# A change to a kernel

A Trainium2 kernel in raw Bass for eight cores. Each change is traced through the code before it is run; then its result is given, and at the end why.

## The inputs

From the reference program:

~~~python
D_MODEL = 1024
BATCH = 16
SEQ = 2048
DEPTH = 1
EPS = 1e-6
POOL_WINDOWS = (2, 4, 8, 16)
N_POOL_GROUPS = len(POOL_WINDOWS)
POOL_WIDTH = D_MODEL // 2
POOL_GC = POOL_WIDTH // N_POOL_GROUPS
HEAD_DIM = 64
N_Q_HEADS = (D_MODEL // 2) // HEAD_DIM
N_KV_HEADS = 2
GROUP = N_Q_HEADS // N_KV_HEADS
ATTN_WIDTH = N_Q_HEADS * HEAD_DIM
KV_WIDTH = N_KV_HEADS * HEAD_DIM
WINDOW = 128
BLOCK = 128
NEG_INF = -1e30
ROPE_THETA = 500000.0
ROT_DIM = HEAD_DIM // 4
N_BRANCHES = 2
GATE_WIDTH = N_BRANCHES * D_MODEL
IN_SPLITS = (POOL_WIDTH, POOL_WIDTH + ATTN_WIDTH, POOL_WIDTH + ATTN_WIDTH + KV_WIDTH,
             POOL_WIDTH + ATTN_WIDTH + 2 * KV_WIDTH)
IN_WIDTH = POOL_WIDTH + ATTN_WIDTH + 2 * KV_WIDTH + GATE_WIDTH
D_FF = 4 * D_MODEL
def setup_inputs(seed: int = 0) -> dict:
    key = jax.random.key(seed)
    ks = jax.random.split(key, 16)
    nrm = jax.random.normal
    f32 = jnp.float32
    def gain(k):
        return 1.0 + 0.1 * nrm(k, (DEPTH, D_MODEL), f32)
    return {
        "x": nrm(ks[0], (BATCH, SEQ, D_MODEL), f32),
        "g_mix_pre": gain(ks[1]),
        "w_in": nrm(ks[2], (DEPTH, D_MODEL, IN_WIDTH), f32) * D_MODEL ** -0.5,
        "b_in": 0.02 * nrm(ks[3], (DEPTH, IN_WIDTH), f32),
        "w_pool": nrm(ks[4], (DEPTH, N_POOL_GROUPS, POOL_GC, POOL_GC), f32) * POOL_GC ** -0.5,
        "pool_scale": 1.0 + 0.1 * nrm(ks[5], (DEPTH, POOL_WIDTH), f32),
        "attn_sinks": 0.5 * nrm(ks[6], (DEPTH, N_Q_HEADS), f32),
        "w_branch_pool": nrm(ks[7], (DEPTH, POOL_WIDTH, D_MODEL), f32) * POOL_WIDTH ** -0.5,
        "w_branch_attn": nrm(ks[8], (DEPTH, ATTN_WIDTH, D_MODEL), f32) * ATTN_WIDTH ** -0.5,
        "w_out": nrm(ks[9], (DEPTH, D_MODEL, D_MODEL), f32) * D_MODEL ** -0.5,
        "g_mix_post": gain(ks[10]),
        "g_mlp_pre": gain(ks[11]),
        "w_up": nrm(ks[12], (DEPTH, D_MODEL, D_FF), f32) * D_MODEL ** -0.5,
        "w_down": nrm(ks[13], (DEPTH, D_FF, D_MODEL), f32) * D_FF ** -0.5,
        "g_mlp_post": gain(ks[14]),
    }
~~~

## The kernel

This version passes the check below. Parts that the changes do not touch are left out, as marked.

~~~python
import contextlib
import numpy as np
import concourse.bass as bass
import concourse.mybir as mybir
from concourse.bass_utils import run_bass_kernel_spmd
F32 = mybir.dt.float32
BF16 = mybir.dt.bfloat16
I32 = mybir.dt.int32
AF = mybir.ActivationFunctionType
ALU = mybir.AluOpType
AX = mybir.AxisListType
NCORES = 8
# ... lines 13 to 16 left out
T = 512
NT = TOK_PER_CORE // T
LAST = NT - 1
EPS = 1e-6
ROPE_THETA = 500000.0
MAGIC = 12582912.0
# ... lines 23 to 30 stand in the diff
        self.known = known
        self.seen = {}
        self.value = {}
        self.sem = {}
    def inc(self, sem, *key, by=1):
        self.value[sem] = self.value.get(sem, 0) + by
        self.seen[(sem,) + key] = (sem, self.value[sem])
        return self.sem[sem], by
    def same(self, sem, *key, as_):
        self.seen[(sem,) + key] = self.seen[as_]
    def ge(self, sem, *key):
        name, value = self.known[(sem,) + key] if self.known is not None else ("c_dve", 1)
        return self.sem[name], value
def build_once(known):
    nc = bass.Bass("TRN2", target_bir_lowering=False, dynamic_dma_scratch_size=4096)
    es = contextlib.ExitStack()
    ev = Events(known)
    inc, same, ge = ev.inc, ev.same, ev.ge
# ... lines 49 to 52 left out
    w_u = din("w_u", [128, 8, 512])
    w_mix = din("w_mix", [8, 128, 3072])
    w_pool = din("w_pool", [128, 4, 128])
    w_out = din("w_out", [128, 8, 1024])
    w_up = din("w_up", [32, 128, 1024])
    w_down = din("w_down", [32, 128, 1024])
# ... lines 59 to 69 left out
    s_wup = scratch("s_wup", [32, 128, 1024], BF16)
    s_wdn = scratch("s_wdn", [32, 128, 1024], BF16)
# ... lines 72 to 83 left out
    def sb(name, shape, dt):
        t = at(name, shape, dt, place[0])
        place[0] = (end[0] + 31) // 32 * 32
        return t
    zone_up = place[0]
    wqkv = sb("wqkv", [128, 8, 768], BF16)
    wu = sb("wu", [128, 8, 512], BF16)
    xin = sb("xin", [128, 2, 1024], F32)
    htok = sb("htok", [128, 2, 1024], BF16)
    up = sb("up", [128, 4, 528], F32)
    ptmp = sb("ptmp", [128, 2, 528], F32)
# ... lines 95 to 101 stand in the diff
    vb = sb("vb", [128, 8, 128], BF16)
    place[0] = zone_up + 65536
    zone_mix = place[0]
    wmix = sb("wmix", [128, 8, 3072], BF16)
    zone_dn = zone_mix + 32768
    hT = sb("hT", [128, 3, 8, 512], BF16)
    wout = sb("wout", [128, 8, 1024], BF16)
# ... lines 109 to 131 left out
    maskp_i = sb("maskp_i", [128, 128], I32)
    maskc = sb("maskc", [128, 128], BF16)
    maskp = sb("maskp", [128, 128], BF16)
    wpool = sb("wpool", [128, 4, 128], BF16)
# ... lines 136 to 144 stand in the diff
    tmpc = sb("tmpc", [128, 16], F32)
    wup = at("wup", [128, 32, 8, 128], BF16, zone_up)
# ... lines 147 to 162 left out
    pa = es.enter_context(nc.psum_tensor("pa", [128, 1024], F32))
    pb = es.enter_context(nc.psum_tensor("pb", [128, 1024], F32))
    ps = es.enter_context(nc.psum_tensor("ps", [128, 2, 2, 256], F32))
    pt = es.enter_context(nc.psum_tensor("pt", [128, 512], F32))
    pv = es.enter_context(nc.psum_tensor("pv", [128, 512], F32))
    ps_bank = [ps[:, n, :, :].rearrange("p a b -> p (a b)") for n in range(2)]
# ... lines 169 to 171 left out
    pt16 = bank16(6)
    ps_alt = pa[:, :].rearrange("p (k g n) -> p k g n", k=2, g=2)
    tmpn = gt[:].rearrange("p a b n -> p a (b n)")
    diffs = (diff_even, diff_odd)
    wpoolf = gt[:, 0, 0, :].rearrange("p (g c) -> p g c", g=4)
# ... lines 177 to 183 stand in the diff
        ev.sem[name] = es.enter_context(nc.semaphore("d_" + name))
    PRE, POST, MLP, FF = range(4)
# ... lines 186 to 198 stand in the diff
        r0 = n * T + b * 128
        return slice(r0, r0 + 128)
    def x_buffer(n, b):
        return xres[:, b % 2, :] if n < 2 and b >= 2 else xin[:, b % 2, :]
    def x_loaded(n, b):
# ... lines 204 to 212 stand in the diff
        return 0 if t < LAST - 1 or (b + LAST - t) % 2 == 0 else 2
    def sync_program(sp):
        def const(out, in_, sem, key=""):
            with nc.allow_non_contiguous_dma(reason="small constant load"):
                sp.dma_start(out=out, in_=in_).then_inc(*inc(sem, key, by=16))
        def load_x(n, b):
# ... lines 219 to 222 left out
            sp.dma_start(out=x_buffer(n, b), in_=x_d[rows(n, b), :]).then_inc(*inc(x_loaded(n, b), n, b, by=16))
        def norm_out(n, b):
            sp.wait_ge(*ge("h", n, b))
            sp.dma_start(out=h_d[rows(n, b), :], in_=htok[:, b % 2, :]).then_inc(*inc("hst%d" % (b % 2), n, b, by=16))
            if n > 1 and n * 4 + b + 2 < NT * 4:
                load_x(*divmod(n * 4 + b + 2, 4))
        def norm_back(n, b):
            sp.wait_ge(*ge("hst%d" % (b % 2), n, b))
            if n >= 3 and b == 0:
                sp.wait_ge(*ge("ga_mm", n - 3, 7))
            s = n % 3
            sp.dma_start_transpose(out=hT[:, s, :, b * 128:(b + 1) * 128], in_=h_d[rows(n, b), :]).then_inc(
                *inc("ht%d" % (s * 4 + b), n, b, by=16))
        def load_res(t, b):
            if t > 0 or b >= 2:
                before = divmod(t * 4 + b - 2, 4)
                sp.wait_ge(*ge("xs%d" % (b % 2), *before))
                sp.wait_ge(*ge("h2", *before))
            else:
                sp.wait_ge(*ge("h", 1, 2 + b))
            sp.dma_start(out=xres[:, b % 2, :], in_=x_d[rows(t, b), :]).then_inc(*inc("rl%d" % (b % 2), t, b, by=16))
        def store_x1(t, b):
            sp.wait_ge(*ge("x1", t, b))
            sp.dma_start(out=x1_d[rows(t, b), :], in_=xres[:, b % 2, :]).then_inc(*inc("xs%d" % (b % 2), t, b, by=16))
        def store_h2(t, b):
# ... lines 248 to 258 stand in the diff
            for b in range(4):
                sp.wait_ge(*ge("hs%d" % (b % 2), t, b))
                sp.dma_start_transpose(out=h2T[:, t % 2, :, b * 128:(b + 1) * 128], in_=h2_d[rows(t, b), :]).then_inc(
                    *inc("h2t%d" % ((t % 2) * 4 + b), t, by=16))
# ... lines 263 to 270 left out
        const(sink8[:], attn_sinks.partition_broadcast(128), "c_small")
        for b in range(4):
            load_x(1, b)
        for b in range(4):
            norm_out(1, b)
# ... lines 276 to 279 left out
            norm_back(1, b)
        const(gpost[:], g_mix_post.partition_broadcast(128), "c_gains", "post")
        const(gpre2[:], g_mlp_pre.partition_broadcast(128), "c_gains")
        for t in range(-1, NT):
# ... lines 284 to 287 left out
            if t == LAST:
                sp.wait_ge(*ge("pv_mm", LAST, 7))
                sp.wait_ge(*ge("diff", LAST, 3))
# ... lines 291 to 294 left out
                load_h2T(0)
            if t >= 1:
# ... lines 297 to 302 stand in the diff
            if t >= 1:
                store_h2(t - 1, 3)
                load_res(t, 1)
            if t == LAST:
                sp.wait_ge(*ge("ba_mm", LAST, 7))
# ... lines 308 to 318 stand in the diff
                if 0 <= t < LAST and b >= 2:
                    store_h2(t, b - 2)
# ... lines 321 to 327 left out
        sp.wait_ge(*ge("mixn", LAST, 3))
        sp.dma_start(out=gpost2[:], in_=g_mlp_post.partition_broadcast(128)).then_inc(*inc("gpost2", by=16))
        def load_xb(t, b):
# ... lines 331 to 333 left out
            elif n < 2:
                sp.wait_ge(*ge("xs%d" % n, LAST, 2 + n))
                sp.wait_ge(*ge("h2", LAST, 2 + n))
# ... lines 337 to 341 left out
            sp.dma_start(out=xb[:, n % 3, :], in_=x1_d[rows(t, b), :]).then_inc(*inc("xb%d" % (n % 3), t, b, by=16))
        for n in range(3):
            load_xb(0, n)
        for t in range(NT):
# ... lines 346 to 349 left out
            for b in range(4):
                n = t * 4 + b
                sp.wait_ge(*ge("y", t, b))
                sp.dma_start(out=y_d[rows(t, b), :], in_=xb[:, n % 3, :]).then_inc(*inc("ys%d" % (n % 3), n, by=16))
# ... lines 354 to 357 left out
    def tensor_program(pe):
# ... lines 359 to 363 left out
        def qkv(n, b):
            take(2, "qkvp", n, b, 2)
            take(3, "qkvp", n, b, 2)
            pe.wait_ge(*(ge("hTc", n, b) if n == 0 else ge("ht%d" % (n % 3 * 4 + b), n, b)))
# ... lines 368 to 381 left out
        def qk_transposes(n, b):
            take(6, "qkev", n, b, 1)
            pe.wait_ge(*ge("rope", n, b, 3))
            pe.wait_ge(*ge("qkvp", n, b, 2))
# ... lines 386 to 388 left out
        def pool_in(n, c):
            take(in_bank(n, c), "u", n, c)
            if c == 0:
                for b in range(1, 4):
                    pe.wait_ge(*(ge("hTc", n, b) if n == 0 else ge("ht%d" % (n % 3 * 4 + b), n, b)))
                if n == 0:
                    pe.wait_ge(*ge("w_u"))
            for k in range(8):
                m = pe.matmul(bank[in_bank(n, c)], lhsT=wu[:, k, c * 128:(c + 1) * 128], rhs=hT[:, n % 3, k, :], start=k == 0, stop=k == 7)
            m.then_inc(*inc("u_mm", n, c))
        def fuse(fo):
            take(0, "fused", fo)
            if fo == 0:
                pe.wait_ge(*ge("c_dve", "wpool"))
            for g in range(4):
                m = pe.matmul(bank[0][:, g * 128:(g + 1) * 128], lhsT=wpool[:, g, :],
                              rhs=wmix[:, fo, 2048 + g * 128:2048 + (g + 1) * 128], start=True, stop=True)
            m.then_inc(*inc("fuse_mm", fo))
        def scores(a, hs):
            tb, h = divmod(hs, 2)
            gb = block(a, hs)
# ... lines 410 to 426 stand in the diff
        def prob_transposes(a, hs):
            take(6, "ptm", a, hs, 1)
            pe.wait_ge(*ge("pn", a, hs))
            for j in range(4):
                m = pe.transpose(pt16[:, j, :], pn[:, j, :], ident[:])
            m.then_inc(*inc("pt_mm", a, hs))
        def values(a, hs):
            h = hs % 2
            gb = block(a, hs)
            take(7, "yat", a, hs)
            pe.wait_ge(*ge("ptm", a, hs, 1))
            parts = ([(ptp, (gb - 1) % 8)] if gb > 0 else []) + [(ptc, gb % 8)]
            for n, (probs, ks) in enumerate(parts):
                for kv in range(2):
                    r0 = kv * 64
                    m = pe.matmul(pv[r0:r0 + 64, h * 256:(h + 1) * 256], lhsT=vb[:, ks, r0:r0 + 64],
                                  rhs=probs[:, 2 * kv:2 * kv + 2, :].rearrange("p j q -> p (j q)"),
                                  start=n == 0, stop=n == len(parts) - 1, tile_position=(0, r0))
                    if n == len(parts) - 1:
                        m.then_inc(*inc("pv_mm", a, hs) if kv == 1 else inc("pv_mm", a, hs, 0))
        def gate(t, fo, i):
            name = ("gp", "ga")[i]
            take(2 + i, name, t, fo)
            if t == 0 and i == 0:
                pe.wait_ge(*ge("w_mix%d" % fo))
            for k in range(8):
                c0 = (k * 2 + i) * 128
                m = pe.matmul(bank[2 + i], lhsT=wmix[:, fo, c0:c0 + 128], rhs=hT[:, t % 3, k, :], start=k == 0, stop=k == 7)
            m.then_inc(*inc(name + "_mm", t, fo))
        def branch(t, fo, i):
            name = ("bp_mm", "ba_mm")[i]
            take(i, "t12", t, fo, i)
            if fo == 0 and i == 0:
                pe.wait_ge(*ge("diff", t, 3))
            if t == 0 and i == 0:
                pe.wait_ge(*ge("fused", fo))
            if fo == 0 and i == 1:
                pe.wait_ge(*ge("yat", t, 7))
            for c in range(4):
                c0 = 2048 + (i * 4 + c) * 128
# ... lines 467 to 469 left out
        def mix_out(t, b):
# ... lines 471 to 474 left out
            if t == 0 and b == 0:
                pe.wait_ge(*ge("w_out"))
# ... lines 477 to 483 left out
        pe.wait_ge(*ge("c_dve", "ident"))
# ... lines 485 to 530 left out
        for t in range(NT):
            for b in range(4):
                pe.wait_ge(*ge("h2t%d" % ((t % 2) * 4 + b), t))
            for j in range(32):
# ... lines 535 to 537 left out
                if t == 0 and j % 4 == 0:
                    pe.wait_ge(*ge("wl%d" % (j // 4)))
# ... lines 540 to 542 left out
            for b in range(4):
# ... lines 544 to 547 left out
                for j in range(32):
                    if b == 0:
                        pe.wait_ge(*ge("act", t, j))
                    if t == 0 and b == 0 and j % 4 == 0:
                        pe.wait_ge(*ge("wl%d" % (8 + j // 4)))
# ... lines 553 to 556 left out
    def scalar_program(sc):
        def pre_square(n, b):
            sc.wait_ge(*ge(x_loaded(n, b), n, b))
            if n > 0 or b >= 2:
                before = divmod(n * 4 + b - 2, 4)
                sc.wait_ge(*(ge("h_tr", *before) if before[0] < 1 else ge("hst%d" % (b % 2), *before)))
            sc.activation(out=htok[:, b % 2, :], in_=x_buffer(n, b), func=AF.Square, scale=1.0 / 32.0,
                          accum_out=stat(PRE, n, b, 0)).then_inc(*inc("presq", n, b))
        def copy_hT(n, b):
            sc.wait_ge(*ge("h_tr", n, b))
            sc.copy(out=hT[:, n, :, b * 128:(b + 1) * 128], in_=bank16(4 + b)).then_inc(*inc("hTc", n, b))
        def pool_in(n, c):
            sc.wait_ge(*ge("u_mm", n, c))
            if n > 0:
                sc.wait_ge(*ge("diff", n - 1, c))
                sc.wait_ge(*ge("halo", n - 1))
            sc.activation(out=up[:, c, 16:528], in_=bank[in_bank(n, c)], func=AF.Identity, bias=bug[:, c:c + 1]).then_inc(*inc("u", n, c))
        def qk_evict(n, b):
            gb = (n % 4) * 4 + b
            sc.wait_ge(*ge("qk_tr", n, b))
# ... lines 577 to 583 stand in the diff
            if fo >= 2:
                sc.wait_ge(*ge("merged", t, fo - 2))
            elif t > 0:
                sc.wait_ge(*ge("x1", t - 1, 2 + fo))
            sc.activation(out=gt[:, fo % 2, i, :], in_=bank[2 + i], func=AF.Tanh, scale=0.5,
                          bias=bug[:, 4 + i * 8 + fo:5 + i * 8 + fo]).then_inc(*inc(name, t, fo))
        def exps(a, hs):
            sc.wait_ge(*ge("nm", a, hs))
# ... lines 592 to 601 stand in the diff
            if a >= 2 and hs == 0:
                sc.wait_ge(*ge("ba_mm", a - 2, 7))
            sc.copy(out=yattn[:, a % 2, 2 * h:2 * h + 2, tb * 128:(tb + 1) * 128],
                    in_=pv[:, h * 256:(h + 1) * 256].rearrange("p (g q) -> p g q", g=2)).then_inc(*inc("yat", a, hs))
        def fuse(fo):
            sc.wait_ge(*ge("fuse_mm", fo))
            sc.copy(out=wmix[:, fo, 2048:2560], in_=bank[0]).then_inc(*inc("fused", fo))
        def post_square(t, b):
            sc.wait_ge(*ge("wo_mm", t, b))
            if b >= 2:
                sc.wait_ge(*ge("x1", t, b - 2))
            two = pa if wo_pair(t, b) == 0 else pb
            sc.activation(out=tmpn[:, b % 2, :], in_=two[:, :], func=AF.Square, scale=1.0 / 32.0,
                          accum_out=stat(POST, t, b, 0)).then_inc(*inc("postsq", t, b))
        def x1_square(t, b):
            sc.wait_ge(*ge("x1", t, b))
            if t > 0 or b >= 2:
                sc.wait_ge(*ge("hs%d" % (b % 2), *divmod(t * 4 + b - 2, 4)))
            sc.activation(out=h2b[:, b % 2, :], in_=xres[:, b % 2, :], func=AF.Square, scale=1.0 / 32.0,
                          accum_out=stat(MLP, t, b, 0)).then_inc(*inc("x1sq", t, b))
        for name, tab in (("sint", sint), ("cost", cost)):
            sc.wait_ge(*ge("c_dve", name))
            sc.activation(out=tab[:], in_=angt, func=AF.Sin).then_inc(*inc("c_act", name))
        for b in range(4):
            pre_square(0, b)
# ... lines 627 to 629 left out
        sc.wait_ge(*ge("c_dve", "consts"))
        for b in range(1, 4):
            qk_evict(0, b - 1)
        pre_square(1, 0)
        pre_square(1, 1)
        for t in range(-1, NT):
            a, n = t + 1, t + 2
            for fo in range(8):
# ... lines 638 to 641 left out
                if a < NT and fo >= 2:
                    values(a, fo - 2)
                if 0 < a < NT and fo == 0:
# ... lines 645 to 650 stand in the diff
                    fuse(fo)
                if a < NT:
# ... lines 653 to 663 left out
            for b in range(4):
                if 0 <= t < LAST and b > 0:
                    post_square(t, b - 1)
# ... lines 667 to 673 stand in the diff
                    values(a, 7)
                if 0 <= t < LAST and b > 0:
                    x1_square(t, b - 1)
        for t in range(NT):
            for j in range(32):
# ... lines 679 to 687 left out
                sc.activation(out=rl[:, (t * 32 + j) % 3, :], in_=bank[4 + j % 4], func=AF.Relu).then_inc(*inc("relu", t, j))
            for b in range(4):
# ... lines 690 to 692 left out
                else:
                    sc.wait_ge(*ge("x1", LAST, 2 + b))
                two = pa if b % 2 == 0 else pb
                sc.activation(out=tmp2[:, b % 2, :], in_=two[:, :], func=AF.Square, scale=1.0 / 32.0,
                              accum_out=stat(FF, t, b, 0)).then_inc(*inc("ffsq", t, b))
    def vector_program(ve):
        step = [0]
        def after(m):
            step[0] += 1
            m.then_inc(*inc("c_dve", step[0]))
            ve.wait_ge(*ge("c_dve", step[0]))
            return ("c_dve", step[0])
        def norm(n, b):
            ve.wait_ge(*ge("rs", PRE, n, b))
            if n == 0 and b == 0:
                ve.wait_ge(*ge("c_gpre", ""))
            ve.scalar_tensor_tensor(out=htok[:, b % 2, :], in0=x_buffer(n, b), scalar=stat(PRE, n, b, 2), in1=gpre[:],
                                    op0=ALU.mult, op1=ALU.mult).then_inc(*inc("h", n, b))
        def qkv(n, b):
            gb = (n % 4) * 4 + b
# ... lines 713 to 717 left out
            ve.tensor_tensor(out=vb[:, gb % 8, :], in0=pb[:, 640:768], in1=bqkv[:, 640:768], op=ALU.add).then_inc(*inc("qkvp", n, b, 0))
# ... lines 719 to 723 left out
            bias = bqkv[:, 0:640].rearrange("p (h d) -> p h d", h=10)
            ve.tensor_tensor(out=qkrot[:, b % 2, :, :], in0=heads[:, :, 0:16], in1=bias[:, :, 0:16],
                             op=ALU.add).then_inc(*inc("qkvp", n, b, 1))
# ... lines 727 to 747 stand in the diff
                ve.wait_ge(*ge("pv_mm", *divmod(a * 8 + hs - 1, 8)))
            ve.tensor_tensor(out=ptp[:], in0=pt16[:, 0:4, :], in1=maskp[:].unsqueeze(1).broadcast_to([128, 4, 128]),
                             op=ALU.mult).then_inc(*inc("ptm", a, hs, 0))
            ve.tensor_tensor(out=ptc[:], in0=pt16[:, 0:4, :], in1=maskc[:].unsqueeze(1).broadcast_to([128, 4, 128]),
# ... lines 752 to 761 stand in the diff
                ve.wait_ge(*ge(mm, t, fo))
                g = gt[:, fo % 2, i, :]
                ve.scalar_tensor_tensor(out=g, in0=g, scalar=1.0, in1=bank[i], op0=ALU.add, op1=ALU.mult).then_inc(*inc("t12", t, fo, i))
        def post_gain(t, b):
            two = pa if wo_pair(t, b) == 0 else pb
            ve.wait_ge(*ge("postsq", t, b))
            if t == 0 and b == 0:
                ve.wait_ge(*ge("c_gains", ""))
            ve.tensor_tensor(out=tmpn[:, b % 2, :], in0=two[:, :], in1=gpost[:], op=ALU.mult).then_inc(*inc("mixn", t, b))
        def residual(t, b):
            ve.wait_ge(*ge("rs", POST, t, b))
            ve.wait_ge(*ge("mixn", t, b))
            ve.wait_ge(*ge("rl%d" % (b % 2), t, b))
            ve.scalar_tensor_tensor(out=xres[:, b % 2, :], in0=tmpn[:, b % 2, :], scalar=stat(POST, t, b, 2), in1=xres[:, b % 2, :],
                                    op0=ALU.mult, op1=ALU.add).then_inc(*inc("x1", t, b))
        def mlp_norm(t, b):
            ve.wait_ge(*ge("rs", MLP, t, b))
            ve.scalar_tensor_tensor(out=h2b[:, b % 2, :], in0=xres[:, b % 2, :], scalar=stat(MLP, t, b, 2), in1=gpre2[:],
                                    op0=ALU.mult, op1=ALU.mult).then_inc(*inc("h2", t, b))
        def pool_diff(a, gi):
            w = 2 ** (gi + 1)
            cur = ptmp[:, WIN_LAST[gi], :]
            ve.wait_ge(*ge("win", a, gi, gi))
            diffT = diffs[a % 2]
            if a > 1:
                ve.wait_ge(*ge("bp_mm", a - 2, 7))
            m = ve.scalar_tensor_tensor(out=diffT[:, gi, :], in0=cur[:, 16:528], scalar=1.0 / w, in1=up[:, gi, 16:528],
                                        op0=ALU.mult, op1=ALU.subtract)
            if a % 4 != 0:
                m.then_inc(*inc("diff", a, gi))
                return
            m.then_inc(*inc("win_d", a, gi, 0))
            ve.tensor_tensor(out=tmpc[:, 0:15], in0=cur[:, 16:31], in1=invc[:, gi, 0:15], op=ALU.mult).then_inc(*inc("win_d", a, gi, 1))
            ve.wait_ge(*ge("win_d", a, gi, 1))
            ve.tensor_tensor(out=diffT[:, gi, 0:15], in0=tmpc[:, 0:15], in1=up[:, gi, 16:31], op=ALU.subtract).then_inc(*inc("diff", a, gi))
            ve.wait_ge(*ge("diff", a, gi))
        after(ve.memset(negs[:], NEG))
        ve.wait_ge(*ge("c_pool", "ident"))
        same("c_dve", "ident", as_=after(ve.tensor_copy(out=ident[:], in_=identf)))
        ve.wait_ge(*ge("c_pool", "pos"))
        after(ve.tensor_copy(out=posf, in_=posi))
# ... lines 803 to 805 left out
        c1 = 6.28125
        c2 = float(2.0 * np.pi - 6.28125)
        for name, shift in (("sint", 0.0), ("cost", float(np.pi / 2))):
            if name == "cost":
                ve.wait_ge(*ge("c_act", "sint"))
            after(ve.tensor_scalar(out=angt, in0=ang, scalar1=shift, scalar2=None, op0=ALU.add))
            after(ve.tensor_scalar(out=angk, in0=angt, scalar1=float(1.0 / (2.0 * np.pi)), scalar2=MAGIC, op0=ALU.mult, op1=ALU.add))
            after(ve.tensor_scalar(out=angk, in0=angk, scalar1=-MAGIC, scalar2=None, op0=ALU.add))
            after(ve.scalar_tensor_tensor(out=angt, in0=angk, scalar=-c1, in1=angt, op0=ALU.mult, op1=ALU.add))
            after(ve.scalar_tensor_tensor(out=angt, in0=angk, scalar=-c2, in1=angt, op0=ALU.mult, op1=ALU.add))
            same("c_dve", name, as_=after(ve.tensor_scalar(out=angt, in0=angt, scalar1=3.1415925, scalar2=-3.1415925,
                                                           op0=ALU.min, op1=ALU.max)))
        for b in range(4):
            norm(0, b)
        ve.wait_ge(*ge("c_pool", "mask"))
        after(ve.tensor_copy(out=maskp_i[:], in_=maskf[:, 0, :]))
        after(ve.tensor_copy(out=maskp[:], in_=maskf[:, 1, :]))
        after(ve.tensor_scalar(out=maskc[:], in0=maskp[:], scalar1=-1.0, scalar2=1.0, op0=ALU.mult, op1=ALU.add))
        after(ve.tensor_scalar(out=nsin[:], in0=sint[:], scalar1=-1.0, scalar2=None, op0=ALU.mult))
        ve.wait_ge(*ge("c_pool", "inv"))
        for gi in range(4):
            after(ve.tensor_copy(out=invc[:, gi, :], in_=invi))
        for gi in range(4):
            after(ve.tensor_scalar(out=invc[:, gi, :], in0=invc[:, gi, :], scalar1=float(2 ** (gi + 1)), scalar2=None, op0=ALU.min))
        after(ve.reciprocal(out=invc[:], in_=invc[:]))
# ... lines 831 to 837 stand in the diff
        norm(1, 0)
        norm(1, 1)
        for t in range(-1, NT):
            a, n = t + 1, t + 2
            for fo in range(8):
                if t >= 0 and fo > 0:
                    merge(t, fo - 1)
                if a < NT:
# ... lines 846 to 873 stand in the diff
                if n < NT and t >= 0:
                    qkv(n, b)
# ... lines 876 to 881 left out
        for t in range(NT):
            for j in range(32):
# ... lines 884 to 888 left out
                ve.wait_ge(*ge("relu", t, j))
# ... lines 890 to 892 left out
                ve.tensor_tensor(out=act[:, j, :], in0=r, in1=r, op=ALU.mult).then_inc(*inc("act", t, j))
            for b in range(4):
# ... lines 895 to 898 left out
                ve.scalar_tensor_tensor(out=tmp2[:, b % 2, :], in0=two[:, :], scalar=stat(FF, t, b, 2), in1=gpost2[:],
                                        op0=ALU.mult, op1=ALU.mult).then_inc(*inc("ffn", t, b))
# ... lines 901 to 908 stand in the diff
            po.tensor_scalar(out=stat(kind, t, b, 1), in0=stat(kind, t, b, 0), scalar1=eps, scalar2=None,
                             op0=ALU.add).then_inc(*inc("rs", kind, t, b, "sum"))
            po.wait_ge(*ge("rs", kind, t, b, "sum"))
            po.tensor_tensor(out=stat(kind, t, b, 2), in0=stat(kind, t, b, 1), in1=mhalf[:], op=ALU.pow).then_inc(*inc("rs", kind, t, b))
        def rope(n, b):
            gb = (n % 4) * 4 + b
            q = b % 2
            rot, ra, rb = qkrot[:, q, :, :], ropea[:, q, :, :], ropeb[:, q, :, :]
            po.wait_ge(*ge("qkvp", n, b, 1))
            po.tensor_tensor(out=ra.rearrange("p h (two d) -> p (h two) d", two=2), in0=rot.rearrange("p h (two d) -> p (h two) d", two=2),
                             in1=cost[:, gb, :].unsqueeze(1).broadcast_to([128, 20, 8]), op=ALU.mult).then_inc(*inc("rope", n, b, 0))
            po.tensor_tensor(out=rb[:, :, 0:8], in0=rot[:, :, 8:16], in1=nsin[:, gb, :].unsqueeze(1).broadcast_to([128, 10, 8]),
                             op=ALU.mult).then_inc(*inc("rope", n, b, 1))
            po.tensor_tensor(out=rb[:, :, 8:16], in0=rot[:, :, 0:8], in1=sint[:, gb, :].unsqueeze(1).broadcast_to([128, 10, 8]),
                             op=ALU.mult).then_inc(*inc("rope", n, b, 2))
# ... lines 924 to 926 left out
            po.tensor_tensor(out=qkb[:, q, :].rearrange("p (h d) -> p h d", h=10)[:, :, 0:16], in0=ra, in1=rb,
                             op=ALU.add).then_inc(*inc("rope", n, b, 3))
        def window(a, gi, st):
            src = up[:, gi, :] if st == 0 else ptmp[:, (WIN_FIRST[gi] + st - 1) % 2, :]
            dst = ptmp[:, (WIN_FIRST[gi] + st) % 2, :]
            sh = 2 ** st
            lo = 2 * sh - 1
            if st == 0:
                po.wait_ge(*ge("u", a, gi))
                if gi == 0:
                    po.wait_ge(*(ge("halo", a - 1) if a > 0 else ge("halo", "zero")))
                    if a > 0:
                        po.wait_ge(*ge("diff", a - 1, 3))
            else:
                po.wait_ge(*ge("win", a, gi, st - 1))
            if gi > 0 and st <= 1:
                po.wait_ge(*ge("diff", a, gi - 1))
            po.tensor_tensor(out=dst[:, lo:528], in0=src[:, lo:528], in1=src[:, lo - sh:528 - sh], op=ALU.add).then_inc(
                *inc("win", a, gi, st))
        def halo(a):
            for gi in range(4):
                po.wait_ge(*ge("diff", a, gi))
# ... lines 949 to 951 left out
                po.memset(up[:, :, 0:16], 0.0).then_inc(*inc("halo", a))
        def prob_norm(a, hs):
# ... lines 954 to 971 stand in the diff
        po.wait_ge(*ge("c_pool", "onem"))
        po.affine_select(out=identf, in_=identf, pattern=[[-1, 128]], compare_op=ALU.is_equal, fill=0.0, base=0,
                         channel_multiplier=1).then_inc(*inc("c_pool", "ident"))
        po.affine_select(out=maskf[:, 0, :], in_=maskf[:, 0, :], pattern=[[1, 128]], compare_op=ALU.is_gt, fill=0.0, base=0,
                         channel_multiplier=-1).then_inc(*inc("c_pool", "mask0"))
        po.affine_select(out=maskf[:, 1, :], in_=maskf[:, 1, :], pattern=[[-1, 128]], compare_op=ALU.is_gt, fill=0.0, base=0,
                         channel_multiplier=1).then_inc(*inc("c_pool", "mask"))
        po.iota(posi, pattern=[[128, 16]], base=0, channel_multiplier=1).then_inc(*inc("c_pool", "pos"))
        po.iota(invi, pattern=[[1, 16]], base=1, channel_multiplier=0).then_inc(*inc("c_pool", "inv"))
# ... lines 981 to 993 stand in the diff
            rope(0, b)
        root(PRE, 1, 0, "presq", EPS)
        root(PRE, 1, 1, "presq", EPS)
        for t in range(-1, NT):
            a, n = t + 1, t + 2
            for fo in range(8):
                if fo == 0 and t > 0:
# ... lines 1001 to 1017 stand in the diff
                merge(t, 7)
            if a < LAST:
                halo(a)
            for b in range(4):
                if t >= 0 and b > 0:
# ... lines 1023 to 1029 stand in the diff
        root(POST, LAST, 3, "postsq", 4.0 * EPS)
        root(MLP, LAST, 3, "x1sq", EPS)
        for t in range(NT):
            for b in range(4):
                root(FF, t, b, "ffsq", EPS)
                po.wait_ge(*ge("ffn", t, b))
                n = t * 4 + b
                po.wait_ge(*ge("xb%d" % (n % 3), t, b))
                po.tensor_tensor(out=xb[:, n % 3, :], in0=xb[:, n % 3, :], in1=tmp2[:, b % 2, :], op=ALU.add).then_inc(*inc("y", t, b))
# ... lines 1039 to 1043 left out
    es.close()
# ... lines 1045 to 1049 left out
def kernel(x, g_mix_pre, w_in, b_in, w_pool, pool_scale, attn_sinks, w_branch_pool, w_branch_attn, w_out,
           g_mix_post, g_mlp_pre, w_up, w_down, g_mlp_post):
# ... lines 1052 to 1088 left out
~~~

## The check

Each version is built for the chip and then run in the instruction-level simulator with its race detector on. The run must end, and the outputs must be finite and agree with the reference within bounds. A version can fail by a data race, a semaphore race, a deadlock, NaN or inf, wrong values, a read of memory that it has not written, or a refusal by the build. The simulator fills memory that was never written with NaN and refuses most reads of bytes that still belong to an earlier tile.

## Change 1, to the kernel above

~~~diff
--- before.py
+++ after.py
@@ -23,8 +23,8 @@
 NEG = -1e30
 ENGINE_EVENTS = (
     "qkv_mm", "u_mm", "gp_mm", "ga_mm", "bp_mm", "ba_mm", "s_mm", "pt_mm", "pv_mm", "qk_tr", "fuse_mm", "wo_mm", "up_mm", "dn_mm", "h_tr",
-    "presq", "hTc", "u", "qkev", "gp", "ga", "ex", "es", "yat", "fused", "postsq", "x1sq", "relu", "ffsq", "c_act",
-    "h", "qkvp", "cp", "mx", "nm", "nms", "ptm", "den", "rec", "t12", "mixn", "x1", "h2", "diff", "win_d", "act", "ffn", "c_dve",
+    "presq", "hTc", "u", "qkev", "gp", "ga", "ex", "yat", "fused", "postsq", "x1sq", "relu", "ffsq", "c_act",
+    "h", "qkvp", "cp", "sk", "mx", "nm", "ptm", "rec", "t12", "mixn", "x1", "h2", "diff", "win_d", "act", "ffn", "c_dve",
     "rs", "win", "halo", "pn", "merged", "rope", "y", "c_pool")
 class Events:
     def __init__(self, known):
@@ -95,7 +95,7 @@
     diff_even = sb("diff_even", [128, 4, 512], BF16)
     qT = sb("qT", [128, 4, 4, 128], BF16)
     kT = sb("kT", [128, 16 * 128], BF16)
-    prob = sb("prob", [128, 4, 128], F32)
+    prob = sb("prob", [128, 4, 132], F32)
     pn = sb("pn", [128, 4, 128], BF16)
     ptc = sb("ptc", [128, 4, 128], BF16)
     ptp = sb("ptp", [128, 4, 128], BF16)
@@ -136,9 +136,8 @@
     bug = sb("bug", [128, 20], F32)
     pscale = sb("pscale", [128, 4], F32)
     sink8 = sb("sink8", [128, 8], F32)
-    nsink8 = sb("nsink8", [128, 8], F32)
     stats = sb("stats", [128, 128], F32)
-    att = sb("att", [128, 2, 7, 4], F32)
+    att = sb("att", [128, 2, 4, 4], F32)
     invc = sb("invc", [128, 4, 16], F32)
     negs = sb("negs", [128, 1], F32)
     mhalf = sb("mhalf", [128, 1], F32)
@@ -177,7 +176,7 @@
     for name in ENGINE_EVENTS:
         ev.sem[name] = es.enter_context(nc.semaphore(name))
     dma_events = ["c_gpre", "c_qkv", "c_small", "c_gains", "w_qkv", "w_u", "w_out", "gpost2"]
-    dma_events += ["w_mix%d" % f for f in range(8)] + ["cast%d" % c for c in range(16)] + ["wl%d" % c for c in range(16)]
+    dma_events += ["w_mix%d" % f for f in range(8)] + ["cast%d" % c for c in range(32)] + ["wl%d" % c for c in range(16)]
     dma_events += ["xl0", "xl1", "xl2", "xl3", "hst0", "hst1", "rl0", "rl1", "xs0", "xs1", "hs0", "hs1", "xb0", "xb1", "xb2", "ys0", "ys1", "ys2"]
     dma_events += ["ht%d" % n for n in range(12)] + ["h2t%d" % n for n in range(8)]
     for name in dma_events:
@@ -186,13 +185,11 @@
     def stat(kind, t, b, n):
         c = ((kind * 2 + t % 2) * 4 + b) * 4 + n
         return stats[:, c:c + 1]
-    MX, NM, NMS, SUM, ES, DEN, REC = range(7)
+    MX, NM, SUM, REC = range(4)
     def small(hs, n):
         return att[:, hs % 2, n, :]
     def of_half(t8, h):
         return t8.rearrange("p (kv h g) -> p h kv g", kv=2, h=2)[:, h, :, :]
-    def four(ap):
-        return ap.rearrange("p (kv g) -> p kv g", kv=2)
     def block(a, hs):
         return (a % 4) * 4 + hs // 2
     def rows(n, b):
@@ -204,9 +201,12 @@
         return "xl%d" % (b if n < 2 else b % 2)
     def score_bank(a, hs):
         return 0 if a == 0 and hs % 2 == 1 else 4
-    def score_parts(a, hs):
-        s = ps_alt if score_bank(a, hs) == 0 else ps
-        return [s[:, :, :, c:c + 128].rearrange("p a b n -> p (a b) n") for c in (0, 128)]
+    def scores_of(a, hs):
+        return ps_alt if score_bank(a, hs) == 0 else ps
+    def score_part(a, hs, c0, c1):
+        return scores_of(a, hs)[:, :, :, c0:c1].rearrange("p a b n -> p (a b) n")
+    def key_columns(gb):
+        return slice((15 - gb) * 128, (16 - gb) * 128)
     def in_bank(n, c):
         return c % 2 if n == 0 else 4 + c % 2
     def wo_pair(t, b):
@@ -248,11 +248,13 @@
             sp.wait_ge(*ge("h2", t, b))
             sp.dma_start(out=h2_d[rows(t, b), :], in_=h2b[:, b % 2, :]).then_inc(*inc("hs%d" % (b % 2), t, b, by=16))
         def load_up(c):
-            sp.wait_ge(*ge("cast%d" % c))
+            for half in range(2):
+                sp.wait_ge(*ge("cast%d" % (2 * c + half)))
             sp.dma_start(out=wup[:, 4 * c:4 * c + 4, :, :].rearrange("p j k n -> p j (k n)"),
                          in_=s_wup[4 * c:4 * c + 4].rearrange("j p n -> p j n")).then_inc(*inc("wl%d" % c, by=16))
         def load_dn(c):
-            sp.wait_ge(*ge("cast%d" % (8 + c)))
+            for half in range(2):
+                sp.wait_ge(*ge("cast%d" % (16 + 2 * c + half)))
             sp.dma_start(out=wdn[:, 4 * c:4 * c + 4, :],
                          in_=s_wdn[4 * c:4 * c + 4].rearrange("j p n -> p j n")).then_inc(*inc("wl%d" % (8 + c), by=16))
         def load_h2T(t):
@@ -297,6 +299,10 @@
                 store_x1(t - 1, 3)
                 store_h2(t - 1, 2)
                 load_res(t, 0)
+            if t == 0:
+                for b in range(3):
+                    norm_out(2, b)
+                    norm_back(2, b)
             if 0 <= t and t + 2 < NT:
                 norm_out(t + 2, 3)
                 norm_back(t + 2, 3)
@@ -308,11 +314,11 @@
                 for c in range(5):
                     load_dn(c)
             for b in range(1, 4):
-                if t + 3 < NT:
+                if 0 <= t and t + 3 < NT:
                     norm_out(t + 3, b - 1)
                 if t >= 0:
                     store_x1(t, b - 1)
-                if t + 3 < NT:
+                if 0 <= t and t + 3 < NT:
                     norm_back(t + 3, b - 1)
                 if t == LAST:
                     store_h2(t, b - 1)
@@ -410,17 +416,17 @@
             f = score_bank(a, hs)
             take(f, "ex", a, hs, 3)
             take(f + 1, "ex", a, hs, 3)
-            s = ps_alt if f == 0 else ps
+            s = scores_of(a, hs)
             pe.wait_ge(*ge("qkev", a, tb, 1))
             for g2 in range(2):
                 for kv in range(2):
                     r0 = kv * 64
                     lhsT = qT[r0:r0 + 64, tb, 2 * h + g2, :]
                     if gb > 0:
-                        m = pe.matmul(s[:, kv, g2, :], lhsT=lhsT, rhs=kT[r0:r0 + 64, (gb - 1) * 128:(gb + 1) * 128],
+                        m = pe.matmul(s[:, kv, g2, :], lhsT=lhsT, rhs=kT[r0:r0 + 64, (15 - gb) * 128:(17 - gb) * 128],
                                       start=True, stop=True, tile_position=(r0, 0))
                     else:
-                        m = pe.matmul(s[:, kv, g2, 128:256], lhsT=lhsT, rhs=kT[r0:r0 + 64, 0:128],
+                        m = pe.matmul(s[:, kv, g2, 0:128], lhsT=lhsT, rhs=kT[r0:r0 + 64, key_columns(0)],
                                       start=True, stop=True, tile_position=(r0, 0))
                     if g2 == 1:
                         m.then_inc(*inc("s_mm", a, hs, kv))
@@ -577,7 +583,7 @@
             if n > 0:
                 sc.wait_ge(*ge("s_mm", n - 1, 2 * b + 1, 1))
             sc.copy(out=qT[:, b, :, :], in_=pt16[:, 0:4, :]).then_inc(*inc("qkev", n, b, 0))
-            sc.copy(out=kT[:, gb * 128:(gb + 1) * 128], in_=pt16[:, 4, :]).then_inc(*inc("qkev", n, b, 1))
+            sc.copy(out=kT[:, key_columns(gb)], in_=pt16[:, 4, :]).then_inc(*inc("qkev", n, b, 1))
         def gate(t, fo, i):
             name = ("gp", "ga")[i]
             sc.wait_ge(*ge(name + "_mm", t, fo))
@@ -592,10 +598,8 @@
             if a > 0 or hs > 0:
                 sc.wait_ge(*ge("pn", *divmod(a * 8 + hs - 1, 8)))
             for j in range(4):
-                sc.activation(out=prob[:, j, :], in_=score_parts(a, hs)[1][:, j, :], func=AF.Exp, scale=0.125, bias=small(hs, NM)[:, j:j + 1],
-                              accum_out=small(hs, SUM)[:, j:j + 1]).then_inc(*inc("ex", a, hs, j))
-            sc.wait_ge(*ge("nms", a, hs))
-            sc.activation(out=small(hs, ES), in_=small(hs, NMS), func=AF.Exp).then_inc(*inc("es", a, hs))
+                sc.activation(out=prob[:, j, 0:129], in_=score_part(a, hs, 0, 129)[:, j, :], func=AF.Exp, scale=0.125,
+                              bias=small(hs, NM)[:, j:j + 1], accum_out=small(hs, SUM)[:, j:j + 1]).then_inc(*inc("ex", a, hs, j))
         def values(a, hs):
             tb, h = divmod(hs, 2)
             sc.wait_ge(*ge("pv_mm", a, hs))
@@ -645,6 +649,8 @@
                     qk_evict(a, 3)
                 if t < 0 and fo in EARLY_NORMS:
                     pre_square(*EARLY_NORMS[fo])
+                if t == 0 and fo in SQUARES_2:
+                    pre_square(2, SQUARES_2[fo])
                 if t >= 0:
                     gate(t, fo, 0)
                 if t == 0:
@@ -667,7 +673,7 @@
                 if n < NT:
                     if t >= 0 and b > 0:
                         qk_evict(n, b - 1)
-                    if t < NT - 3 and (t >= 0 or b >= 2):
+                    if 0 <= t < NT - 3:
                         pre_square(t + 3, b)
                     pool_in(n, b)
                 if a < NT and b == 0:
@@ -727,21 +733,18 @@
             ve.tensor_tensor(out=qkb[:, b % 2, :].rearrange("p (h d) -> p h d", h=10)[:, :, 16:64], in0=heads[:, :, 16:64],
                              in1=bias[:, :, 16:64], op=ALU.add).then_inc(*inc("qkvp", n, b, 2))
         def score_max(a, hs):
-            h = hs % 2
             ve.wait_ge(*ge("s_mm", a, hs, 0))
             ve.wait_ge(*ge("s_mm", a, hs, 1))
+            ve.tensor_scalar(out=scores_of(a, hs)[:, :, :, 128:129].rearrange("p a b n -> p a (b n)"), in0=of_half(sink8[:], hs % 2),
+                             scalar1=8.0, scalar2=None, op0=ALU.mult).then_inc(*inc("sk", a, hs))
             mask = maskp_i[:].unsqueeze(1).broadcast_to([128, 4, 128])
-            s_prev, s_cur = score_parts(a, hs)
-            data = s_prev if block(a, hs) > 0 else negs[:].unsqueeze(1).broadcast_to([128, 4, 128])
-            ve.copy_predicated(out=s_cur, mask=mask, data=data).then_inc(*inc("cp", a, hs))
+            data = score_part(a, hs, 128, 256) if block(a, hs) > 0 else negs[:].unsqueeze(1).broadcast_to([128, 4, 128])
+            ve.copy_predicated(out=score_part(a, hs, 0, 128), mask=mask, data=data).then_inc(*inc("cp", a, hs))
             ve.wait_ge(*ge("cp", a, hs))
-            ve.tensor_reduce(out=small(hs, MX), in_=s_cur, axis=AX.X, op=ALU.max).then_inc(*inc("mx", a, hs))
+            ve.wait_ge(*ge("sk", a, hs))
+            ve.tensor_reduce(out=small(hs, MX), in_=score_part(a, hs, 0, 129), axis=AX.X, op=ALU.max).then_inc(*inc("mx", a, hs))
             ve.wait_ge(*ge("mx", a, hs))
-            ve.scalar_tensor_tensor(out=four(small(hs, NM)), in0=four(small(hs, MX)), scalar=-0.125, in1=of_half(nsink8[:], h),
-                                    op0=ALU.mult, op1=ALU.min).then_inc(*inc("nm", a, hs))
-            ve.wait_ge(*ge("nm", a, hs))
-            ve.tensor_tensor(out=four(small(hs, NMS)), in0=four(small(hs, NM)), in1=of_half(sink8[:], h),
-                             op=ALU.add).then_inc(*inc("nms", a, hs))
+            ve.tensor_scalar(out=small(hs, NM), in0=small(hs, MX), scalar1=-0.125, scalar2=None, op0=ALU.mult).then_inc(*inc("nm", a, hs))
         def prob_parts(a, hs):
             ve.wait_ge(*ge("pt_mm", a, hs))
             if a > 0 or hs > 0:
@@ -752,10 +755,7 @@
                              op=ALU.mult).then_inc(*inc("ptm", a, hs, 1))
         def denominators(a, hs):
             ve.wait_ge(*ge("ex", a, hs, 3))
-            ve.wait_ge(*ge("es", a, hs))
-            ve.tensor_tensor(out=small(hs, DEN), in0=small(hs, SUM), in1=small(hs, ES), op=ALU.add).then_inc(*inc("den", a, hs))
-            ve.wait_ge(*ge("den", a, hs))
-            ve.reciprocal(out=small(hs, REC), in_=small(hs, DEN)).then_inc(*inc("rec", a, hs))
+            ve.reciprocal(out=small(hs, REC), in_=small(hs, SUM)).then_inc(*inc("rec", a, hs))
         def merge(t, fo):
             for i, (gate, mm) in enumerate((("gp", "bp_mm"), ("ga", "ba_mm"))):
                 ve.wait_ge(*ge(gate, t, fo))
@@ -831,7 +831,6 @@
         ve.wait_ge(*ge("c_small", ""))
         same("c_dve", "wpool", as_=after(ve.tensor_tensor(out=wpool[:], in0=wpoolf, in1=pscale[:].unsqueeze(2).broadcast_to([128, 4, 128]),
                                                           op=ALU.mult)))
-        after(ve.tensor_scalar(out=nsink8[:], in0=sink8[:], scalar1=-1.0, scalar2=None, op0=ALU.mult))
         same("c_dve", "consts", as_=after(ve.tensor_scalar(out=bug[:, 4:20], in0=bug[:, 4:20], scalar1=0.5, scalar2=None, op0=ALU.mult)))
         for b in range(4):
             qkv(0, b)
@@ -846,28 +845,32 @@
                     score_max(a, fo)
                 if fo == 0 and t > 0:
                     post_gain(t - 1, 3)
-                if t < 0 and fo % 2 == 0:
+                if t < 0 and fo % 2 == QKV_1_IN:
                     qkv(1, fo // 2)
+                if t < 0 and fo in EARLY_NORMS:
+                    norm(*EARLY_NORMS[fo])
+                if t < 0 and fo in FIRST_DIFF_AT:
+                    pool_diff(a, FIRST_DIFF_AT[fo])
                 if a < NT and fo > 0:
                     prob_parts(a, fo - 1)
                 if a < NT:
                     denominators(a, fo)
                 if fo == 0 and t > 0:
                     residual(t - 1, 3)
-                if a < NT and fo in DIFF_AT:
+                if 0 < a < NT and fo in DIFF_AT:
                     pool_diff(a, DIFF_AT[fo])
-                if t < 0 and fo in EARLY_NORMS:
-                    norm(*EARLY_NORMS[fo])
                 if fo == 2 and t > 0:
                     mlp_norm(t - 1, 2)
-                if fo == 4 and 0 <= t and t + 2 < NT:
+                if t == 0 and fo in NORMS_2:
+                    norm(2, NORMS_2[fo])
+                if fo == 4 and 0 < t and t + 2 < NT:
                     norm(t + 2, 3)
                 if fo == 5 and t > 0:
                     mlp_norm(t - 1, 3)
             if t >= 0:
                 merge(t, 7)
             for b in range(4):
-                if t < NT - 3 and (t >= 0 and b >= 1 or b == 3):
+                if 0 <= t < NT - 3 and b >= 1:
                     norm(t + 3, b - 1)
                 if 0 <= t < LAST and b > 0:
                     post_gain(t, b - 1)
@@ -901,8 +904,12 @@
     WIN_FIRST = (0, 1, 1, 0)
     WIN_LAST = (0, 0, 1, 1)
     WIN_AT = {0: ((0, 0),), 1: ((1, 0), (1, 1)), 2: ((2, 0), (2, 1)), 3: ((2, 2),), 4: ((3, 0), (3, 1)), 5: ((3, 2),), 6: ((3, 3),)}
-    EARLY_NORMS = {0: (1, 2), 2: (1, 3), 5: (2, 0), 7: (2, 1)}
+    EARLY_NORMS = {0: (1, 2), 2: (1, 3)}
     DIFF_AT = {0: 0, 1: 1, 3: 2, 6: 3}
+    QKV_1_IN = 0
+    FIRST_DIFF_AT = {1: 0, 2: 1, 4: 2, 7: 3}
+    SQUARES_2 = {0: 0, 1: 1, 3: 2, 4: 3}
+    NORMS_2 = {1: 0, 2: 1, 4: 2, 5: 3}
     def pool_program(po):
         def root(kind, t, b, sq, eps):
             po.wait_ge(*ge(sq, t, b))
@@ -954,18 +961,21 @@
             po.wait_ge(*ge("rec", a, hs))
             if a > 0 or hs > 0:
                 po.wait_ge(*ge("pt_mm", *divmod(a * 8 + hs - 1, 8)))
-            po.tensor_tensor(out=pn[:], in0=prob[:], in1=small(hs, REC).unsqueeze(2).broadcast_to([128, 4, 128]),
+            po.tensor_tensor(out=pn[:], in0=prob[:, :, 0:128], in1=small(hs, REC).unsqueeze(2).broadcast_to([128, 4, 128]),
                              op=ALU.mult).then_inc(*inc("pn", a, hs))
         def merge(t, fo):
             po.wait_ge(*ge("t12", t, fo, 1))
             if t > 0 and fo == 0:
                 po.wait_ge(*ge("wo_mm", t - 1, 3))
             po.tensor_tensor(out=merged[:, fo, :], in0=gt[:, fo % 2, 0, :], in1=gt[:, fo % 2, 1, :], op=ALU.add).then_inc(*inc("merged", t, fo))
+        def cast_mix(f):
+            po.dma_start(out=wmix[:, f, :], in_=w_mix[f]).then_inc(*inc("w_mix%d" % f, by=16))
         def cast_mlp(c):
-            src, dst = (w_up, s_wup) if c < 8 else (w_down, s_wdn)
-            c0 = (c % 8) * 4
-            po.dma_start(out=dst[c0:c0 + 4], in_=src[c0:c0 + 4]).then_inc(*inc("cast%d" % c, by=16))
+            src, dst = (w_up, s_wup) if c < 16 else (w_down, s_wdn)
+            c0 = (c % 16) * 2
+            po.dma_start(out=dst[c0:c0 + 2], in_=src[c0:c0 + 2]).then_inc(*inc("cast%d" % c, by=16))
         po.dma_start(out=wqkv[:], in_=w_qkv).then_inc(*inc("w_qkv", by=16))
+        po.dma_start(out=wu[:], in_=w_u).then_inc(*inc("w_u", by=16))
         po.memset(mhalf[:], -0.5).then_inc(*inc("c_pool", "mhalf"))
         po.memset(identf, 1.0).then_inc(*inc("c_pool", "one"))
         po.memset(maskf, 1.0).then_inc(*inc("c_pool", "onem"))
@@ -981,13 +991,6 @@
         po.memset(up[:, :, 0:16], 0.0).then_inc(*inc("halo", "zero"))
         for b in range(4):
             root(PRE, 0, b, "presq", EPS)
-            if b == 2:
-                po.dma_start(out=wu[:], in_=w_u).then_inc(*inc("w_u", by=16))
-        for f in range(4):
-            po.dma_start(out=wmix[:, f, :], in_=w_mix[f]).then_inc(*inc("w_mix%d" % f, by=16))
-        for f in range(4, 8):
-            po.dma_start(out=wmix[:, f, :], in_=w_mix[f]).then_inc(*inc("w_mix%d" % f, by=16))
-        po.dma_start(out=wout[:], in_=w_out).then_inc(*inc("w_out", by=16))
         po.wait_ge(*ge("c_dve", "consts"))
         po.wait_ge(*ge("c_act", "cost"))
         for b in range(4):
@@ -1001,17 +1004,28 @@
                     root(POST, t - 1, 3, "postsq", 4.0 * EPS)
                 if t >= 0 and fo > 0:
                     merge(t, fo - 1)
-                if a < NT:
+                if 0 < a < NT:
                     for gi, st in WIN_AT.get(fo, ()):
                         window(a, gi, st)
                 if t < 0 and fo in EARLY_NORMS:
                     root(PRE, *EARLY_NORMS[fo], "presq", EPS)
-                if t < 0 and fo % 2 == 0:
+                if t == 0 and fo in SQUARES_2:
+                    root(PRE, 2, SQUARES_2[fo], "presq", EPS)
+                if t < 0 and fo % 2 == QKV_1_IN:
                     rope(1, fo // 2)
                 if a < NT:
                     prob_norm(a, fo)
-                if 0 <= t < 4 and 2 <= fo < 6:
-                    cast_mlp(4 * t + fo - 2)
+                if t < 0:
+                    for gi, st in WIN_AT.get(fo, ()):
+                        window(a, gi, st)
+                if t < 0 and fo % 2 == 0:
+                    cast_mix(fo // 2)
+                if t == 0 and fo < 4:
+                    cast_mix(4 + fo)
+                if t == 0 and fo == 5:
+                    po.dma_start(out=wout[:], in_=w_out).then_inc(*inc("w_out", by=16))
+                if 1 <= t and 1 <= fo < 7 and 6 * (t - 1) + fo - 1 < 32:
+                    cast_mlp(6 * (t - 1) + fo - 1)
                 if fo == 1 and t > 0:
                     root(MLP, t - 1, 3, "x1sq", EPS)
             if t >= 0:
@@ -1023,7 +1037,7 @@
                     root(POST, t, b - 1, "postsq", 4.0 * EPS)
                 if n < NT and t >= 0:
                     rope(n, b)
-                if t < NT - 3 and (t >= 0 or b >= 2):
+                if 0 <= t < NT - 3:
                     root(PRE, t + 3, b, "presq", EPS)
                 if t >= 0 and b > 0:
                     root(MLP, t, b - 1, "x1sq", EPS)
~~~

### Trace

1. Inventory, in diff order.
- Semaphores: "es", "nms", "den" go and "sk" comes; cast0..15 becomes cast0..31.
- `prob` becomes [128,4,132]; `nsink8` goes; `att` has 4 rows.
- `score_parts` becomes `score_part`; kT columns are reversed by `key_columns`.
- `load_up`/`load_dn` wait on two casts each.
- SP moves tile 2's `norm_out`/`norm_back` from t=-1 to t=0.
- PE scores: current block in columns 0:128, previous in 128:256.
- ACT: `exps` reads 0:129; tile 2's squares move to t=0.
- DVE: `score_max` writes the sink into column 128; `denominators` loses the add; norms and diffs are reordered.
- Pool: weight DMAs spread over t and fo; windows at t=-1 follow `prob_norm`; 32 MLP casts.

2. Space. zone_up in bytes: wqkv 12288, wu 8192, xin 8192, htok 4096, up 8448, ptmp 4224, diff_even, qT and kT 4096 each, prob 4*132*4=2112, pn, ptc and ptp 1024 each, vb 2048. The sum is 64960, below 65536, and each size is a multiple of 32. It fits.

3. Semaphore count. Engine names are 15+14+17+8=54. DMA names are 8+(8+32+16)+18+20=102. The total of 156 is under the 256 on the core, of which some are reserved.

4. Reversed keys. For gb=1 the rhs is kT[14*128:16*128]. Block 1 was stored at `key_columns(1)`, 14*128..15*128, and block 0 at 15*128..16*128. Score columns 0:128 are therefore the current block and 128:256 the previous one. For gb=15 the slice is 0:256, in bounds. For gb=0 the write goes to 0:128 from `key_columns(0)`. The order agrees with the new `score_part` uses.

5. Sink arithmetic. The column holds 8*sink; `scale=0.125` with bias -0.125*max gives exp(sink-m), and `accum_out` over 129 columns includes it in SUM. The max also includes it. `of_half` indexes (kv, g), matching `s[:, kv, g2]`. Pool reads only `prob[:, :, 0:128]`. The fp32 DVE write to PSUM is a 4-byte dtype, and its only tensor input is in SBUF. The formula is right.

6. Does the sink destroy a needed score? Column 128 is key 0 of the previous block. `maskf[:, 0, :]` keeps 1 where column - partition > 0, so mask column 0 is 0 for every query. The overwritten value is never selected, so the values survive.

7. Is the sink write ordered with the copy that reads that area? The DVE sequence is: `ve.tensor_scalar(out=scores_of(a, hs)[:, :, :, 128:129]...)` incrementing "sk"; then `data = score_part(a, hs, 128, 256) if block(a, hs) > 0 else negs...`; then `ve.copy_predicated(out=score_part(a, hs, 0, 128), mask=mask, data=data)`; then `ve.wait_ge(*ge("cp", a, hs))`; then `ve.wait_ge(*ge("sk", a, hs))`.
- a=0, hs=0 and 1: block 0, data is `negs`, and columns 0:128 and 128 are disjoint. No conflict.
- a=0, hs=2: block 1, data is columns 128:256 of `ps`. The sink instruction writes column 128 of the same four rows immediately before. No wait separates the two; the "sk" wait comes after the copy.
- A middle trip, a=3, hs=5, block 14, repeats this, as does a=7, hs=7, block 15.
The two s_mm waits stand before the sink write and do not order it against the copy.

8. Could one DVE queue supply the order? The Trainium skill's VectorE page states that the DRAIN between DVE ops does not make a same-engine read-after-write safe without a semaphore, with stale reads measured. The kernel follows that rule itself: "cp" is awaited before the reduction, "mx" before NM, "mixn" before the residual, and `after()` waits on each setup op. Here the reading access pattern includes the column being written, whether or not the mask selects it. This is an unordered write/read of PSUM bytes.

9. The att rows. SUM of slot hs%2 is rewritten by `exps(hs)`, which waits on "pn" of hs-1; that follows rec(hs-1) and hence rec(hs-2) on DVE. The removed "nms", "es" and "den" waits guarded only removed rows. Their former readers are gone.

10. Tile 2 at t=0. ACT squares (2,0), (2,1), (2,2), (2,3) at fo 0, 1, 3, 4; Pool roots come at the same fo, DVE norms at 1, 2, 4, 5. `pre_square(2,2)` at fo=3 needs hst0 of (2,0), stored by SP after h(2,0) from DVE fo=1; `norm_out(2,0)` also issues `load_x(2,2)`. (2,3) needs h(2,1) from fo=2. SP then does `norm_out(2,3)` before tile 3's blocks. From t=1 on, `norm(t + 2, 3)` at fo=4 covers the fourth block. No cycle shows here.

11. Windows at t=-1. win(0,0,0) follows prob_norm(0,0) on Pool fo=0; DVE takes diff 0 at fo=1. win(0,1,1) at fo=1 serves diff 1 at fo=2; win(0,2,2) at fo=3 serves fo=4; win(0,3,3) at fo=6 serves fo=7. Windows that wait on diff(gi-1) find it issued earlier or at the same fo ahead of `denominators`. The printed lines close.
The early norms now stand before `prob_parts(fo-1)` on DVE; PE's loop order at t=-1 is left out, so its effect on bank 6 cannot be settled.

12. Weight DMAs. w_mix 0..3 are issued at t=-1 and 4..7 at t=0, fo 0..3, each before the gate(0, fo) that waits for it; w_out at t=0, fo=5 precedes mix_out(0,0). Casts have index 6(t-1)+fo-1: t=1 gives 0..5, t=6 gives 30 and 31, so all 32 are issued. `load_up(c)` waits on 2c and 2c+1, rows 4c..4c+3; `load_dn(c)` on 16+2c and the next. They match.

13. Weighing. The arithmetic holds, and the visible schedule shows no cycle. The one fault followed through is column 128: written under "sk" and read by `copy_predicated` with no wait between, first at a=0, hs=2. It occurs on every schedule, and the race detector is expected to report it even though the mask hides the value. The forecast is a data race.

Verdict before the run: it fails with a data race (chance of passing: 13 in 100).

### Result

The version failed with a data race.

~~~text
RaceCondition: Single-core race (core 0)
READ(ps) without proper synchronization with prior op WRITE(ps) which is DVE instruction #76, but this READ is only synchronized with DVE instructions through #74.
Prior Instruction I-12872 : DVE TensorScalarPtr out=[dt.float32@ps_set+128:[[1024, 128], [256, 4]]] in=[dt.float32@sink8_84_set:[[8, 128], [4, 2], [1, 2]], 8] op0=AluOpType.mult reverse0=False op1=AluOpType.bypass reverse1=False apply_transpose=False is_tensor_scalar_addr=False is_scalar_tensor_tensor=False is_tensor_tensor_scan=False negate_second_output=False  update:S[sk]++1
Current Instruction I-12873 : DVE CopyPredicated out=[dt.float32@ps_set:[[1024, 128], [256, 4], [1, 128]]] in=[dt.int32@maskp_i_78_set:[[128, 128], [0, 4], [1, 128]], dt.float32@ps_set+128:[[1024, 128], [256, 4], [1, 128]]]  update:S[cp]++1
~~~

## Trying a fix

Step 7 found this: the prior WRITE to `ps_set+128`, updating `sk`, is DVE #76; the CopyPredicated READ from `ps_set+128`, updating `cp`, is ordered only through #74. The `sk` wait must precede the copy. Moving it also keeps covering the `tensor_reduce` and adds no semaphore.

~~~diff
--- before.py
+++ after.py
@@ -740,7 +740,7 @@
             mask = maskp_i[:].unsqueeze(1).broadcast_to([128, 4, 128])
             data = score_part(a, hs, 128, 256) if block(a, hs) > 0 else negs[:].unsqueeze(1).broadcast_to([128, 4, 128])
+            ve.wait_ge(*ge("sk", a, hs))
             ve.copy_predicated(out=score_part(a, hs, 0, 128), mask=mask, data=data).then_inc(*inc("cp", a, hs))
             ve.wait_ge(*ge("cp", a, hs))
-            ve.wait_ge(*ge("sk", a, hs))
             ve.tensor_reduce(out=small(hs, MX), in_=score_part(a, hs, 0, 129), axis=AX.X, op=ALU.max).then_inc(*inc("mx", a, hs))
             ve.wait_ge(*ge("mx", a, hs))
~~~

The copy now starts only after the sink column is written, and `sk` is incremented by the instruction just before it on the same queue, so the wait cannot deadlock. Space and semaphore totals stay the same. Mask column 0 is 0, so the sink is never selected as a score. The remaining risk is a fault the first one hid, in the moved tile 2 norms or the left-out PE order. The printed dependencies close, so a pass is likely. Chance of passing: 82 in 100.

The patched version passed the check.

The run confirms that the message's pair was the fault. The two versions differ only in where the `sk` wait stands, so the pass is owed to that wait; it was a pass in the simulator and not on a chip, and the left-out PE order was run but is not shown. The patch also orders the pair for block 0, where the copy reads `negs` and the two instructions share no bytes. "The `sk` wait must precede the copy" is too strong: the sink write could instead follow the `cp` wait.

## Why change 1 failed

The deciding rule is the VectorE skill page's, enforced by the detector: queue order or the DRAIN does not make a same-engine read-after-write safe. Before the change only PE wrote the previous block's scores that the copy takes as `data`, and the `s_mm` waits covered them. By the code's mask a stale read of column 128 would never be selected, so final values would not change. The PSUM page's bank collision needs two engines, or two TensorE writes from different row tiles; both accesses are DVE.

The trace in hindsight. The forecast was right; steps 7 and 8 decided it. The offsets fit the a=0, hs=2 named in step 7. The zone's 64960 bytes, the 156 semaphores and the 32 casts recount the same. Step 6 holds: the mask hides the value, though the order was still missing. The bank 6 doubt in step 11 and the no-cycle reading in step 10 rest partly on left-out lines; the patched version keeps that schedule and passed, which settles both for the simulator only.

To carry over. When a change places a value in a PSUM column beside data, compare its access pattern with the whole operands of the other instructions that touch that area, those on the same engine and masked elements included, and check that a wait (on the same engine, a wait or an explicit drain) stands between the write and each of them that overlaps it or, on another engine, touches its bank and quadrant at all.
